# A change to a kernel

A Trainium2 kernel in Tile. Each change is traced through the code before it is run; then its result is given, and at the end why.

## The inputs

From the reference program:

~~~python
D_MODEL = 1024
BATCH = 1
SEQ = 1024
DEPTH = 1
CHUNK = 64
Q_BLOCK = 128
HEAD_DIM = 64
FOX_HEADS = 8
SB_HEADS = 8
FOX_WIDTH = FOX_HEADS * HEAD_DIM
SB_WIDTH = SB_HEADS * HEAD_DIM
MIX_WIDTH = FOX_WIDTH + SB_WIDTH
IN_SPLITS = (FOX_WIDTH, FOX_WIDTH, FOX_WIDTH, FOX_WIDTH, FOX_HEADS,
             SB_WIDTH, SB_WIDTH, SB_WIDTH, SB_WIDTH)
IN_WIDTH = 4 * FOX_WIDTH + FOX_HEADS + 4 * SB_WIDTH
DEEPNORM_ALPHA = (2.0 * DEPTH) ** 0.25
DEEPNORM_BETA = (8.0 * DEPTH) ** -0.25
LN_EPS = 1e-5
kernel_name = "hybrid_fox_stickbreaking_deepnorm_adaln"
_drawn_inputs = setup_inputs
def setup_inputs(seed: int = 0) -> dict:
    key = jax.random.key(seed)
    ks = jax.random.split(key, 16)
    x = jax.random.normal(ks[0], (BATCH, SEQ, D_MODEL), jnp.float32)
    c = jax.random.normal(ks[1], (BATCH, D_MODEL), jnp.float32)
    w_ada = jax.random.normal(ks[2], (DEPTH, D_MODEL, 3 * D_MODEL), jnp.float32) * (0.5 * D_MODEL ** -0.5)
    b_ada = 0.02 * jax.random.normal(ks[3], (DEPTH, 3 * D_MODEL), jnp.float32)
    col_scale = []
    for idx, w in enumerate(IN_SPLITS):
        is_value = idx in (2, 6)
        col_scale.append(jnp.full((w,), DEEPNORM_BETA if is_value else 1.0, jnp.float32))
    col_scale = jnp.concatenate(col_scale)
    w_in = jax.random.normal(ks[4], (DEPTH, D_MODEL, IN_WIDTH), jnp.float32) * (D_MODEL ** -0.5) * col_scale
    b_f = 2.0 + 0.5 * jax.random.normal(ks[5], (DEPTH, FOX_HEADS), jnp.float32)
    w_out = jax.random.normal(ks[6], (DEPTH, MIX_WIDTH, D_MODEL), jnp.float32) * (MIX_WIDTH ** -0.5) * DEEPNORM_BETA
    ln_g = 1.0 + 0.02 * jax.random.normal(ks[7], (DEPTH, D_MODEL), jnp.float32)
    ln_b = 0.02 * jax.random.normal(ks[8], (DEPTH, D_MODEL), jnp.float32)
    return {"x": x, "c": c, "w_ada": w_ada, "b_ada": b_ada, "w_in": w_in, "b_f": b_f,
            "w_out": w_out, "ln_g": ln_g, "ln_b": ln_b}
def setup_inputs(seed=0):
    import zlib
    import numpy as np
    out = dict(_drawn_inputs(seed))
    spreads = {}
    factors = {'b_ada': 8.0, 'b_f': 64.0, 'ln_g': 8.19, 'ln_b': 8.56}
    for name, (base, spread) in spreads.items():
        noise = np.random.default_rng([zlib.crc32(name.encode()), seed]).standard_normal(out[name].shape)
        drawn = base * np.exp(spread * noise) if base else spread * noise
        out[name] = __import__('jax').numpy.asarray(drawn.astype(out[name].dtype))
    for name, factor in factors.items():
        out[name] = (out[name] * factor).astype(out[name].dtype)
    return out
~~~

## The kernel

This version passes the check below.

~~~python
from contextlib import ExitStack
import concourse.bass as bass
import concourse.tile as tile
from concourse import mybir
from concourse.masks import make_identity
from concourse._compat import with_exitstack
F32 = mybir.dt.float32
F32R = mybir.dt.float32r
AF = mybir.ActivationFunctionType
ALU = mybir.AluOpType
P = 128
SEQ = 1024
D = 1024
NB = 8
NPAIR = 8
HD = 64
EPS = 1e-5
ALPHA = 2.0 ** 0.25
SCALE = HD ** -0.5
MASKED = -1.0e30
BIG = 3.0e38
@with_exitstack
def tile_hybrid_layer(
    ctx: ExitStack,
    tc: tile.TileContext,
    x: bass.AP,
    c_t: bass.AP,
    b_ss: bass.AP,
    b_gate: bass.AP,
    w_ss: bass.AP,
    w_gate: bass.AP,
    w_qkg: bass.AP,
    w_vf: bass.AP,
    w_v: bass.AP,
    b_f: bass.AP,
    w_out: bass.AP,
    ln_g: bass.AP,
    ln_b: bass.AP,
    out: bass.AP,
):
    nc = tc.nc
    cp = ctx.enter_context(tc.tile_pool(name="const", bufs=1))
    sb = ctx.enter_context(tc.tile_pool(name="sb", bufs=1))
    ps = ctx.enter_context(tc.tile_pool(name="ps", bufs=1, space=bass.MemoryType.PSUM))
    dr = ctx.enter_context(tc.tile_pool(name="dr", bufs=1, space=bass.MemoryType.DRAM))
    def big(tag, bufs, name, dt=F32, shape=None):
        return sb.tile(shape or [P, 1024], dt, tag=tag, bufs=bufs, name=name)
    def att_tile(name, dt=F32):
        return big("att", 6, name, dt)
    def pt_tile(name, dt=F32R, shape=None):
        return big("pt", 3, name, dt, shape or [P, 2, 1024])
    def acc_tile(name):
        return ps.tile([P, 512], F32, tag="acc", bufs=2, name=name)
    def pv_tile(name, which=0):
        return ps.tile([P, 512], F32, tag=f"pv{which}", bufs=1, name=name)
    def t_tile(name):
        return ps.tile([P, 512], F32, tag="T", bufs=2, name=name)
    def s_tile(name):
        return ps.tile([P, 2, 512], F32, tag="S", bufs=1, name=name)
    RING = 5
    WARM = (4, 1, 1, 1, 1)
    NORM_ON = {6: nc.vector, 7: nc.vector}
    FLOG = 8
    FROW = 16
    GATE = 20
    SPACE = 10
    BEHIND = 1
    def after(*instructions):
        stack = ExitStack()
        for i in instructions:
            stack.enter_context(tc.issue_after(i.ins))
        return stack
    ident = cp.tile([P, P], F32, tag="ident", name="ident")
    make_identity(nc, ident)
    causal = cp.tile([P, P], F32, tag="causal", name="causal")
    nc.gpsimd.memset(causal, 0.0)
    nc.gpsimd.affine_select(out=causal, in_=causal, pattern=[[-1, P]], base=0,
                            channel_multiplier=1, compare_op=ALU.is_ge, fill=MASKED)
    ones = cp.tile([P, 1], F32, tag="ones", name="ones")
    nc.gpsimd.memset(ones, 1.0)
    half = cp.tile([P, 1], F32R, tag="half", name="half")
    nc.gpsimd.memset(half.bitcast(F32), 0.5)
    qz = [[cp.tile([P, P], F32R, tag=f"qz{h}{b}", name=f"qz{h}{b}") for b in range(2)] for h in range(2)]
    for h in range(2):
        for t in qz[h]:
            nc.gpsimd.memset(t.bitcast(F32), 0.0)
    gate = cp.tile([P, D], F32, tag="gate", name="gate")
    mhalf = cp.tile([P, 1], F32, tag="mhalf", name="mhalf")
    nc.gpsimd.memset(mhalf, -0.5)
    y_dr = dr.tile([NPAIR, P, SEQ], F32, tag="y_dr", name="y_dr")
    wo_dr = dr.tile([2, NPAIR, P, D], F32, tag="wo_dr", name="wo_dr")
    f_dr = dr.tile([8, SEQ], F32, tag="f_dr", name="f_dr")
    def raw_tile(name):
        return sb.tile([P, 528], F32, tag="wraw", bufs=2, name=name)
    def ring_w(key):
        return [sb.tile([P, 528], F32R, tag=tag, bufs=RING, name=f"{tag}_{key}") for tag in ("whi", "wlo")]
    def fetch_w(key, src, n, scale=None, home=None):
        raw = raw_tile(f"raw_{key}")[:, :n]
        nc.sync.dma_start(raw, src)
        if scale is not None:
            nc.gpsimd.tensor_tensor(raw, raw, scale, op=ALU.mult)
        hi, lo = home or ring_w(key)
        nc.gpsimd.tensor_scalar(hi[:, :n], raw, 1.0, 1.0, op0=ALU.mult, op1=ALU.mult)
        nc.gpsimd.tensor_tensor(lo[:, :n], raw, hi.bitcast(F32)[:, :n], op=ALU.subtract)
        return hi, lo
    def fetch_half(p, m, h):
        return fetch_w(f"{p}_{m}_{h}", w_qkg[p, m, h], 512)
    def fetch_m(p, m):
        return [fetch_half(p, m, h) for h in range(2)]
    E = mybir.EngineType
    pe_order = tc.manual_schedule(engines={E.PE})
    pe_order.__enter__()
    start_order = tc.manual_schedule(engines={E.SP})
    start_order.__enter__()
    c_sb = cp.tile([P, NB], F32, tag="c_sb", name="c_sb")
    xt, wss_sb, late_x = [], [], []
    def load_x(t):
        if t == 6:
            late_x.append(pt_tile("x_67", F32))
        xi = att_tile(f"x_{t}") if t < 6 else late_x[0][:, t - 6, :]
        nc.sync.dma_start(xi, x[t * P:(t + 1) * P, :])
        xt.append(xi)
    def load_ss(kb):
        t = sb.tile([P, 2, D], F32, tag="v", bufs=3, name=f"wss_{kb}")
        for a in ((0, 1), (1, 2)) if kb < 6 else ((0, 2),):
            nc.sync.dma_start(t[:, a[0]:a[1], :], w_ss[kb, :, a[0]:a[1], :])
        wss_sb.append(t)
    bss_sb = cp.tile([P, NB, 2], F32, tag="bss", name="bss_sb")
    nc.scalar.dma_start(c_sb, c_t)
    nc.scalar.dma_start(bss_sb, b_ss)
    for t in range(2):
        load_x(t)
    nc.gpsimd.tensor_scalar_add(bss_sb[:, :, 0], bss_sb[:, :, 0], 1.0)
    cm = cp.tile([P, NB], F32, tag="cm", name="cm")
    sc = cp.tile([P, NB], F32, tag="sc", name="sc")
    nc.scalar.activation(cm, c_sb, AF.Sigmoid)
    nc.gpsimd.tensor_tensor(sc, cm, c_sb, op=ALU.mult)
    sc_all = s_tile("sc_all")
    def busy(n, acc, m=4):
        for _ in range(n):
            nc.tensor.matmul(acc.rearrange("p (a b) -> p a b", a=4)[:, :m, :], ident,
                             ident.rearrange("p (a b) -> p a b", a=1).to_broadcast([P, m, P]),
                             start=True, stop=True)
    busy(WARM[0], sc_all[:, 0, :])
    for kt in range(NB):
        nc.tensor.matmul(sc_all[:, kt // 4, kt % 4 * P:][:, :P], sc[:, kt:kt + 1].to_broadcast([P, P]), ident,
                         start=True, stop=True)
    powed = [None]
    def ln_finish(st, name):
        mv = sb.tile([P, 2], F32, tag="mv", bufs=3, name=f"mv_{name}")
        nc.vector.bn_aggr(mv, st)
        rs = sb.tile([P, 2], F32, tag="rs", bufs=3, name=f"rs_{name}")
        nc.gpsimd.tensor_scalar_add(rs[:, 0:1], mv[:, 1:2], EPS)
        powed[0] = nc.gpsimd.tensor_tensor(rs[:, 0:1], rs[:, 0:1], mhalf, op=ALU.pow)
        return mv, rs
    def ln_stats(src, name):
        st = sb.tile([P, 3, 6], F32, tag="st", bufs=3, name=f"st_{name}")[:, :2, :]
        nc.vector.bn_stats(st[:, 0, :], src[:, 0:512])
        nc.vector.bn_stats(st[:, 1, :], src[:, 512:1024])
        return ln_finish(st, name)
    u_hi = [big(f"u{kb}", 1, f"uh_{kb}", F32R) for kb in range(NB)]
    u_lo = [big(f"v{kb}", 1, f"ul_{kb}", F32R) for kb in range(NB)]
    modc = cp.tile([P, NB, 2], F32, tag="modc", name="modc")
    norm = {}
    def norm_stats(t):
        mv, rs = norm[t] = ln_stats(xt[t], f"a{t}")
        if t not in NORM_ON:
            nc.gpsimd.tensor_scalar(rs[:, 1:2], mv[:, 0:1], rs[:, 0:1], -1.0, op0=ALU.mult, op1=ALU.mult)
    def norm_x(t, a=0, b=D):
        mv, rs = norm[t]
        xs = xt[t][:, a:b]
        if t in NORM_ON:
            return NORM_ON[t].tensor_scalar(xs, xs, mv[:, 0:1], rs[:, 0:1], op0=ALU.subtract, op1=ALU.mult)
        return nc.scalar.activation(xs, xs, AF.Identity, scale=rs[:, 0:1], bias=rs[:, 1:2])
    turn_of = []
    def in_turn(make, *args):
        with after(*turn_of):
            turn_of[:] = [make(*args)]
        return turn_of[0]
    def mod_part(kb, i):
        w = wss_sb[kb][:, i, :].rearrange("p (a b) -> p a b", a=2)
        return nc.vector.tensor_tensor_reduce(out=w, in0=sc_all, in1=w, op0=ALU.mult, op1=ALU.add, scale=1.0,
                                              scalar=bss_sb[:, kb, i:i + 1], accum_out=modc[:, kb, i:i + 1])
    def mod_terms(kb, parts=(0, 1)):
        for i in parts:
            in_turn(mod_part, kb, i)
    xT = {}
    def u_turn(kb, a=0, b=512, tp=None, tiles=None):
        tp = xT[kb, a] = tp or t_tile(f"xT_{kb}_{a}")
        for t in tiles or range(a // P, b // P):
            nc.tensor.transpose(tp[:, t * P - a:t * P - a + P], xt[t][:, kb * P:(kb + 1) * P], ident)
    def u_round(kb, a=0, b=512):
        full = xT[kb, a][:, :b - a]
        nc.scalar.activation(u_hi[kb][:, a:b], full, AF.Identity, scale=modc[:, kb, 0:1], bias=modc[:, kb, 1:2])
        return nc.scalar.activation(full, full, AF.Identity, scale=modc[:, kb, 0:1], bias=modc[:, kb, 1:2])
    def u_split(kb):
        full = raw_tile(f"u_full_{kb}")[:, :512]
        psum = xT.pop((kb, 0))[:, :512]
        s, b = (modc[:, kb, i:i + 1] for i in range(2))
        nc.scalar.activation(u_hi[kb][:, :512], psum, AF.Identity, scale=s, bias=b)
        last = nc.scalar.activation(full, psum, AF.Identity, scale=s, bias=b)
        nc.gpsimd.tensor_tensor(u_lo[kb][:, :512], full, u_hi[kb].bitcast(F32)[:, :512], op=ALU.subtract)
        return last
    def u_rest(kb, a=0, b=512):
        return nc.vector.tensor_tensor(u_lo[kb][:, a:b], xT.pop((kb, a))[:, :b - a],
                                       u_hi[kb].bitcast(F32)[:, a:b], op=ALU.subtract)
    def evac_q(p, ch, acc, qst, heads):
        s = slice(ch * 512, ch * 512 + 512)
        for h in heads:
            r = slice(h * HD, h * HD + HD)
            o = slice((1 - h) * HD, (1 - h) * HD + HD)
            nc.scalar.activation(qst[h][r, s], acc[r, :], AF.Copy, scale=SCALE)
            nc.vector.scalar_tensor_tensor(qst[h][o, s], acc[r, :], SCALE, qst[h].bitcast(F32)[r, s],
                                           op0=ALU.mult, op1=ALU.subtract)
    def evac_k(p, ch, acc, kst, klo, heads):
        s = slice(ch * 512, ch * 512 + 512)
        for h in heads:
            r = slice(h * HD, h * HD + HD)
            o = slice((1 - h) * HD, (1 - h) * HD + HD)
            first = nc.scalar.copy(kst[h][r, s], acc[r, :])
            if ch == 1 and p in (2, 4, 6):
                key_casts[:] = [first]
            kf = kst[h].bitcast(F32)
            nc.sync.dma_start(kf[o, s], kf[r, s])
            last = nc.vector.tensor_tensor(klo[r, s], acc[r, :], kf[r, s], op=ALU.subtract)
        return first, last
    def evac_g(p, ch, acc, sg):
        s = slice(ch * 512, ch * 512 + 512)
        nc.scalar.activation(sg[:, s], acc, AF.Tanh, scale=0.5)
        nc.vector.scalar_tensor_tensor(sg[:, s], sg[:, s], 1.0, acc, op0=ALU.add, op1=ALU.mult)
    def m_step(acc, tiles, kt, ch):
        hi, lo = tiles[kt // 4]
        c = slice((kt % 4) * P, (kt % 4) * P + P)
        s = slice(ch * 512, ch * 512 + 512)
        nc.tensor.matmul(acc, hi[:, c], u_hi[kt][:, s], start=(kt == 0), stop=False)
        nc.tensor.matmul(acc, hi[:, c], u_lo[kt][:, s], start=False, stop=False)
        nc.tensor.matmul(acc, lo[:, c], u_hi[kt][:, s], start=False, stop=(kt == NB - 1))
    qst, kst, klo, sgt, vt = {}, {}, {}, {}, {}
    key_casts = []
    def make_q(p):
        qst[p] = [big("q", 4, f"q_{p}_{h}", F32R) for h in range(2)]
    def make_k(p):
        kst[p] = [big("k", 4, f"k_{p}_{h}", F32R) for h in range(2)]
        klo[p] = big("kl", 2, f"kl_{p}", F32R)
    def make_g(p):
        sgt[p] = big("sg", 2, f"sg_{p}")
    def evac_m(p, m, ch, acc, heads=(0, 1)):
        if m == 0:
            evac_q(p, ch, acc, qst[p], heads)
        elif m == 1:
            return evac_k(p, ch, acc, kst[p], klo[p], heads)
        else:
            evac_g(p, ch, acc, sgt[p])
    def gen_m(p, m):
        tiles = fetch_m(p, m)
        yield
        (make_q, make_k, make_g)[m](p)
        for ch in ((1, 0) if m == 2 and p >= 4 else (0, 1)):
            acc = acc_tile(f"m_{p}_{m}_{ch}")
            for kt in range(NB):
                m_step(acc, tiles, kt, ch)
                if kt == NB - 1:
                    evac_m(p, m, ch, acc)
                yield
    fsb = cp.tile([P, 8, NB], F32, tag="fsb", name="fsb")
    flf = cp.tile([P, 1 + 8 * NB], F32, tag="flf", name="flf")
    nc.gpsimd.memset(flf[:, 0:1], 0.0)
    later = cp.tile([P, 8, NB], F32, tag="later", name="later")
    nc.gpsimd.memset(later, 1.0)
    nc.gpsimd.memset(later[:, :, 0:1], 0.0)
    v_evacs = []
    def make_v(g):
        for p in (2 * g, 2 * g + 1):
            vt[p] = sb.tile([P, NB, 256], F32R, tag="v", bufs=3, name=f"v_{p}")
    def v_tile(g, t, acc, quarters):
        n = 264 if g == 1 else 256
        ts_ = slice(t * P, (t + 1) * P)
        for kt in range(NB):
            hi, lo = quarters[kt // 2]
            s = slice((kt % 2) * n, (kt % 2) * n + n)
            nc.tensor.matmul(acc[:, :n], u_hi[kt][:, ts_], hi[:, s], start=(kt == 0), stop=False)
            nc.tensor.matmul(acc[:, :n], u_lo[kt][:, ts_], hi[:, s], start=False, stop=False)
            nc.tensor.matmul(acc[:, :n], u_hi[kt][:, ts_], lo[:, s], start=False, stop=(kt == NB - 1))
            if kt in (1, 3, 5):
                yield
        for i in range(2):
            v4 = vt[2 * g + i].rearrange("p t (x c) -> p t x c", c=HD)
            a4 = acc[:, i * P:(i + 1) * P].rearrange("p (x c) -> p x c", c=HD)
            v_evacs.append(nc.scalar.copy(v4[:, t, 0::3, :], a4))
            v_evacs.append(nc.vector.tensor_tensor(v4[:, t, 1:3, :], a4, v4.bitcast(F32)[:, t, 0::3, :],
                                                   op=ALU.subtract))
        if g == 1:
            nc.vector.tensor_tensor(fsb[:, :, t], acc[:, 256:264], bf_sb, op=ALU.add)
        yield
    def gen_v(g, quarters=None, tiles=range(NB)):
        n = 264 if g == 1 else 256
        if quarters is None:
            quarters = []
            for h in range(4):
                src = w_vf[h] if g == 1 else w_v[g - (g > 1), h]
                quarters.append(fetch_w(f"v{g}_{h}", src, 2 * n))
        yield
        if g:
            make_v(g)
        for t in tiles:
            yield from v_tile(g, t, acc_tile(f"v_{g}_{t}"), quarters)
    def gen_forget():
        ff = fsb.rearrange("p h t -> p (h t)")
        ab = cp.tile([P, 64], F32, tag="fab", name="fab")
        lf = flf[:, 1:]
        nc.vector.scalar_tensor_tensor(ab, ff, -1.0, ff, op0=ALU.mult, op1=ALU.max)
        nc.scalar.activation(ab, ab, AF.Exp, scale=-1.0)
        nc.scalar.activation(ab, ab, AF.Ln, bias=1.0)
        for _ in range(FLOG):
            yield
        with after(*lows):
            nc.vector.scalar_tensor_tensor(lf, ff, 0.0, ab, op0=ALU.min, op1=ALU.subtract)
        pre = ff
        nc.vector.tensor_tensor_scan(pre, flf[:, 0:64], later.rearrange("p h t -> p (h t)"), initial=0.0,
                                     op0=ALU.add, op1=ALU.mult)
        for _ in range(FROW):
            yield
        scratch = att_tile("fscratch")
        tri, fr = scratch[:, :P], scratch[:64, P:2 * P]
        nc.gpsimd.memset(tri, 1.0)
        nc.gpsimd.affine_select(out=tri, in_=tri, pattern=[[1, P]], base=0,
                                channel_multiplier=-1, compare_op=ALU.is_ge, fill=0.0)
        fp = t_tile("fcum")[:, :64]
        nc.tensor.matmul(fp, tri, lf, start=True, stop=False)
        nc.tensor.matmul(fp, ones.to_broadcast([P, P]), pre, start=False, stop=True)
        fc = cp.tile([P, 64], F32, tag="fab", name="fc")
        nc.scalar.activation(fc, fp, AF.Copy, scale=-1.0)
        yield
        yield
        ft = t_tile("frow")[:64, :P]
        nc.tensor.transpose(ft, fc, ident)
        nc.scalar.copy(fr, ft)
        nc.sync.dma_start(f_dr.rearrange("h (t p) -> (h t) p", p=P), fr)
        yield
    fb = {}
    def load_fb(hh):
        fb[hh] = att_tile(f"fb_{hh}")
        nc.scalar.dma_start(fb[hh], f_dr[hh:hh + 1, :].to_broadcast([P, SEQ]))
    st_w, st_pt = {}, {}
    zq = {}
    turn = [0, 0]
    def att_query(u):
        p, h, i = u
        zq[u] = z = qz[h][turn[h] % 2]
        turn[h] += 1
        r = slice(h * HD, h * HD + HD)
        nc.scalar.copy(z[r, :], qst[p][h].bitcast(F32)[r, i * P:i * P + P])
    masks, scaled, lows = [], [], []
    def att_causal(u):
        p, h, i = u
        if p >= 4:
            if not masks:
                masks.append(pv_tile("causal_ps", 1)[:, :P])
                nc.vector.tensor_copy(masks[0], causal)
            f = fb[2 * (p - 4) + h]
            dg = slice(i * P, i * P + P)
            nc.vector.tensor_tensor(f[:, dg], f[:, dg], masks[0], op=ALU.add)
    def att_scores(u, following):
        p, h, i = u
        z = zq.pop(u)
        ke = (i + 1) * P
        ns = 1 if ke <= 512 else 2
        w = ke // ns
        qs = slice(i * P, i * P + P)
        if p >= 4:
            f = fb[2 * (p - 4) + h]
        S = s_tile(f"S_{p}_{h}_{i}")
        for s in range(ns):
            ks = slice(s * w, s * w + w)
            nc.tensor.matmul(S[:, s, :w], qst[p][h][:, qs], kst[p][h][:, ks], start=True, stop=False)
            nc.tensor.matmul(S[:, s, :w], z, klo[p][:, ks], start=False, stop=True)
        v3 = lambda a: a[:, :ke].rearrange("p (a b) -> p a b", a=ns)
        if p >= 4:
            a = att_tile(f"a_{p}_{h}_{i}")
            nm = sb.tile([P, 1], F32, tag="nm", bufs=4, name=f"nm_{p}_{h}_{i}")
            l = sb.tile([P, 1], F32, tag="l", bufs=4, name=f"l_{p}_{h}_{i}")
            with after(*lows):
                nc.vector.tensor_tensor_reduce(out=v3(a), in0=S[:, :ns, :w], in1=v3(f),
                                               op0=ALU.add, op1=ALU.min, scale=-1.0, scalar=BIG,
                                               accum_out=nm)
            if following:
                att_causal(following)
            nc.scalar.activation(a[:, :ke], a[:, :ke], AF.Exp, scale=-1.0, bias=nm, accum_out=l)
            nc.vector.reciprocal(l, l)
            scaled[:] = [*scaled[-3:],
                         nc.gpsimd.tensor_scalar(a[:, :ke], a[:, :ke], l, 1.0, op0=ALU.mult, op1=ALU.mult)]
            st_w[u] = a
        else:
            kp = att_tile(f"kp_{p}_{h}_{i}")
            be = att_tile(f"be_{p}_{h}_{i}")
            with after(*key_casts):
                nc.scalar.activation(v3(kp), S[:, :ns, :w], AF.Sigmoid, scale=-1.0)
            key_casts.clear()
            last_act = nc.scalar.activation(v3(be), S[:, :ns, :w], AF.Sigmoid)
            lo = max(ke - 512, 0)
            rv = kp[:, lo:ke][:, ::-1]
            last_dve = nc.vector.tensor_tensor_scan(rv, rv, floor[:, :ke - lo], initial=0.0,
                                                    op0=ALU.mult, op1=ALU.max)
            if lo:
                rv = kp[:, :lo][:, ::-1]
                last_dve = nc.vector.tensor_tensor_scan(rv, rv, floor[:, P:P + 1].to_broadcast([P, lo]),
                                                        initial=kp[:, lo:lo + 1], op0=ALU.mult, op1=ALU.max)
            nc.gpsimd.tensor_tensor(be[:, :ke - 1], be[:, :ke - 1], kp[:, 1:ke], op=ALU.mult)
            nc.gpsimd.memset(be[:, ke - 1:ke], 0.0)
            st_w[u] = be
            return last_act, last_dve
    def att_transpose(u, between=()):
        p, h, i = u
        a = st_w.pop(u)
        j, qo = i // 2, (i % 2) * P
        for g in range((i // 4) + 1):
            n = min(4, i + 1 - 4 * g)
            if (p, h, j, g) not in st_pt:
                st_pt[p, h, j, g] = pt_tile(f"pt_{p}_{h}_{j}_{g}", F32R, [P, 2, 4, 256])
            hi, lo = (st_pt[p, h, j, g][:, x] for x in range(2))
            tp = t_tile(f"T_{p}_{h}_{i}_{g}")
            for b in range(n):
                kb = 4 * g + b
                nc.tensor.transpose(tp[:, b * P:(b + 1) * P], a[:, kb * P:(kb + 1) * P], ident)
            t3 = tp[:, :n * P].rearrange("p (a b) -> p a b", a=n)
            nc.scalar.copy(hi[:, :n, qo:qo + P], t3)
            lows[:] = [nc.vector.tensor_tensor(lo[:, :n, qo:qo + P], t3, hi.bitcast(F32)[:, :n, qo:qo + P],
                                               op=ALU.subtract)]
            while between:
                att_pv(*between.pop(0))
    y_last, summed = [], []
    def att_pv(p, h, j):
        acc = pv_tile(f"pv_{p}_{h}_{j}")
        last = 2 * j + 1
        acc2 = acc.rearrange("p (a b) -> p a b", a=2)
        for kb in range(last + 1):
            pt = st_pt[p, h, j, kb // 4][:, :, kb % 4]
            q0 = P if kb == last else 0
            nc.tensor.matmul(acc2[:, :, q0:], vt[p][:, kb, h * P:(h + 1) * P], pt[:, :, q0:],
                             start=(kb == 0), stop=(kb == last))
        if p < 4:
            summed.append((acc, p, h, j))
        else:
            att_sum(acc, p, h, j)
    def att_sum(acc, p, h, j):
        r = slice(h * HD, h * HD + HD)
        o = slice((1 - h) * HD, (1 - h) * HD + HD)
        qs = slice(j * 256, j * 256 + 256)
        ty = sb.tile([P, 512], F32, tag="ty", bufs=2, name=f"ty_{p}_{h}_{j}")
        tm, yt = ty[:, :256], ty[:, 256:]
        nc.scalar.copy(tm[r, :], acc[o, :256])
        nc.vector.tensor_tensor(yt[r, :], acc[r, :256], tm[r, :], op=ALU.add)
        nc.vector.tensor_tensor(yt[r, :], acc[r, 256:], yt[r, :], op=ALU.add)
        nc.gpsimd.tensor_tensor(yt[r, :], yt[r, :], sgt[p][r, qs], op=ALU.mult)
        if p == NPAIR - 1:
            if not y_last:
                y_last.extend([big("sg", 2, "y7h", F32R), big("kl", 2, "y7l", F32R)])
            yh, yl = y_last
            nc.scalar.copy(yh[r, qs], yt[r, :])
            nc.gpsimd.tensor_tensor(yl[r, qs], yt[r, :], yh.bitcast(F32)[r, qs], op=ALU.subtract)
        else:
            nc.sync.dma_start(y_dr[p, r, qs], yt[r, :])
    def chain(gens):
        for g in gens:
            yield from g
    def beside(main, side):
        for x_ in main:
            next(side, None)
            yield
        for _ in side:
            pass
    START = ((0, 0), (0, 1), (0, 2), (1, 0), (1, 1))
    NW = 4
    xt_early = t_tile("xT_early")
    acc0 = [t_tile("st_q0"), acc_tile("st_k0"), acc_tile("st_g0"), pv_tile("st_q1"), pv_tile("st_k1", 1)]
    raw_w, split, split_at, used, early_w = {}, {}, {}, [0], []
    raws = []
    def start_raw(n):
        if used[0] % 2 == 0:
            raws.append(big("qk"[len(raws) // 4], 4, f"raws_{len(raws)}"))
        a = used[0] % 2 * 512
        used[0] += n
        return raws[-1][:, a:a + n * 512]
    def load_w4(kb, n=1):
        raw = start_raw(n).rearrange("p (m c) -> p m c", m=NW)
        src = w_qkg.rearrange("p m h k c -> (p m) h k c")[0:NW, kb // 4, :, kb % 4 * P:(kb % 4 + n) * P]
        nc.sync.dma_start(raw, src.rearrange("m k c -> k m c"))
        for d in range(n):
            raw_w["k", kb + d] = raw[:, :, d * P:(d + 1) * P]
    def load_w1(h, raw=None):
        raw = start_raw(1) if raw is None else raw
        nc.sync.dma_start(raw, w_qkg[START[NW][0], START[NW][1], h])
        raw_w["h", h] = raw.rearrange("p (m c) -> p m c", m=4)
    def start_split(key):
        if key[0] == "h" or key[1] < 3:
            hi, lo = ring_w("st" + key[0] + str(key[1]))
        else:
            if key[1] == 3:
                early_w.append(pt_tile("hw_34"))
            elif key[1] == 5:
                early_w.append(pt_tile("hw_56"))
            home = (early_w[-1][:, (key[1] - 3) % 2, :] if key[1] < 7 else big("sg", 2, "hw_7", F32R))
            hi, lo = home[:, :512], home[:, 512:]
        split[key] = hi, lo
        h3, l3 = (t[:, :512].rearrange("p (m c) -> p m c", m=4) for t in (hi, lo))
        split_at[key] = (nc.scalar.copy(h3, raw_w[key]),
                         nc.gpsimd.tensor_tensor(l3, raw_w[key], h3.bitcast(F32), op=ALU.subtract))
    def start_steps(ns, accs, kb, a=0, b=512, parts=(0, 1), ends=None):
        first, last = ends or (kb == 0, kb == NB - 1)
        s = slice(a, b)
        w = {}
        for n in ns:
            hi, lo = split[("k", kb) if n < NW else ("h", kb // 4)]
            at = n if n < NW else kb % 4
            w[n] = hi[:, at * P:at * P + P], lo[:, at * P:at * P + P]
        if 0 in parts:
            for i in range(2):
                for n in ns:
                    nc.tensor.matmul(accs[n], w[n][i], u_hi[kb][:, s], start=(first and i == 0), stop=False)
        if 1 in parts:
            for n in ns:
                nc.tensor.matmul(accs[n], w[n][0], u_lo[kb][:, s], start=False, stop=last)
    for t in range(2, 4):
        load_x(t)
    load_ss(0)
    load_w4(0)
    load_ss(1)
    load_w4(1)
    load_w1(0)
    load_ss(2)
    load_w4(2)
    load_ss(3)
    load_w4(3)
    load_w1(1)
    for t in range(4):
        norm_stats(t)
        if t:
            norm_x(t - 1)
    FIRST = 256
    norm_x(3, 0, FIRST)
    mod_terms(0)
    for t in range(4):
        u_turn(0, tp=xt_early, tiles=(t,))
        u_turn(1, tp=acc0[NW], tiles=(t,))
        busy(WARM[1 + t], acc0[NW - 1], 4 if t < 2 else 2)
    start_split(("k", 0))
    rounded = u_split(0)
    mod_terms(1)
    with after(rounded):
        norm_x(3, FIRST, D)
    with after(rounded):
        start_split(("k", 1))
    load_ss(4)
    load_w4(4, 2)
    for p in range(2):
        make_q(p)
        make_k(p)
    ALL = range(NW + 1)
    v0_w, v0_raw = {}, {}
    spare = big("sg", 2, "v0_w2", F32R)
    v0_home = {2: (spare[:, :512], spare[:, 512:]),
               3: [sb.tile([P, 512], F32R, tag="ty", bufs=2, name=f"v0_w3_{x}") for x in range(2)]}
    def v0_load(n):
        if n == 0:
            home = sb.tile([P, 4, 512], F32R, tag="v", bufs=3, name="v0_home")
            v0_home.update({m: (home[:, 2 * m], home[:, 2 * m + 1]) for m in range(2)})
        v0_raw[n] = start_raw(1)
        nc.sync.dma_start(v0_raw[n], w_v[0, n])
    def v0_split(n):
        hi, lo = v0_w[n] = v0_home[n]
        nc.scalar.copy(hi, v0_raw[n])
        nc.gpsimd.tensor_tensor(lo, v0_raw[n], hi.bitcast(F32), op=ALU.subtract)
    for kb in range(NB):
        last = kb == NB - 1
        if last:
            start_steps(ALL[:2], acc0, kb)
            for n in range(2):
                evac_m(*START[n], 0, acc0[n])
            start_steps(ALL[2:], acc0, kb)
            break
        start_steps(ALL[:4], acc0, kb, parts=(0,))
        if kb == 0:
            u_turn(2, tp=xt_early)
        elif kb > 1:
            u_turn(kb + 1, tp=xt_early)
        with after(*split_at["k", kb + 1][:1] if kb < 2 else ()):
            rounded = u_split(kb + 1) if kb == 0 else u_round(kb + 1)
        if kb == 0:
            with after(rounded):
                start_split(("h", 0))
            mod_terms(2)
        else:
            parts = range(2 if kb + 2 < NB else 0)
            late = kb in (3, 4)
            mod_terms(kb + 2, () if late else parts[:1])
            rest = in_turn(u_rest, kb + 1)
            mod_terms(kb + 2, parts if late else parts[1:])
        if kb == 0:
            start_steps(ALL[:4], acc0, kb, parts=(1,))
        elif kb == 1:
            start_steps(ALL[:4], acc0, kb, parts=(1,))
            for k in range(2):
                start_steps(ALL[4:], acc0, k)
        else:
            start_steps(ALL[4:], acc0, kb, parts=(0,))
            start_steps(ALL, acc0, kb, parts=(1,))
        if kb == 2:
            start_split(("h", 1))
        elif kb < 2:
            start_split(("k", kb + 2))
        elif kb + 2 < NB:
            with after(rounded):
                for k in ((4, 5) if kb == 3 else (kb + 2,)):
                    start_split(("k", k))
        if kb + 5 < NB:
            load_ss(kb + 5)
            if kb == 0:
                load_w4(6, 2)
        if kb == 2:
            for n in range(2):
                v0_load(n)
            load_x(4)
            for n in range(2, 4):
                v0_load(n)
            for t in range(5, NB):
                load_x(t)
        if kb == 5:
            with after(*split_at["k", NB - 1]):
                for n in range(4):
                    v0_split(n)
            norm_stats(4)
            norm_stats(5)
            norm_x(4)
        if kb == 6:
            with after(rest):
                for t in (6, 7):
                    norm_stats(t)
            make_v(0)
    wg = {}
    def load_gate(kt):
        wg[kt] = att_tile(f"wg_{kt}")
        nc.sync.dma_start(wg[kt], w_gate[kt])
    def gate_term(kt, h):
        s = slice(h * 512, h * 512 + 512)
        if kt == 0:
            nc.vector.tensor_scalar(gate[:, s], wg[kt][:, s], sc[:, 0:1], None, op0=ALU.mult)
        else:
            nc.vector.scalar_tensor_tensor(gate[:, s], wg[kt][:, s], sc[:, kt:kt + 1], gate[:, s],
                                           op0=ALU.mult, op1=ALU.add)
    def gen_gate():
        b = att_tile("bg")
        nc.sync.dma_start(b, b_gate.to_broadcast([P, D]))
        for _ in range(GATE):
            yield
        parts = []
        for h in range(2):
            s = slice(h * 512, h * 512 + 512)
            hi, lo = (t[:, :512] for t in ring_w(f"gate_{h}"))
            nc.gpsimd.tensor_scalar(hi, gate[:, s], 1.0, 1.0, op0=ALU.mult, op1=ALU.mult)
            nc.gpsimd.tensor_tensor(lo, gate[:, s], hi.bitcast(F32), op=ALU.subtract)
            parts.append((hi, lo))
            for _ in range(4):
                yield
        for h in range(2):
            s = slice(h * 512, h * 512 + 512)
            gp = t_tile(f"gate_{h}")
            for i, part in enumerate(parts[h]):
                nc.tensor.matmul(gp, half.to_broadcast([P, P]), part, start=(i == 0), stop=(i == 1))
            nc.vector.scalar_tensor_tensor(gate[:, s], b[:, s], 0.5, gp, op0=ALU.mult, op1=ALU.add)
            yield
            yield
    def late_round(kb):
        u_turn(kb, 512, 1024)
        return u_round(kb, 512, 1024), u_rest(kb, 512, 1024)
    make_g(0)
    late_acc = s_tile("st_late")
    def v_first(t, acc):
        for _ in v_tile(0, t, acc, v0_w):
            pass
    v_first(0, late_acc[:, 0, :])
    with after(*v_evacs):
        for t in (5, 6, 7):
            norm_x(t)
    v_first(1, t_tile("v_0_1"))
    for kt in range(4):
        load_gate(kt)
    v_first(2, late_acc[:, 1, :])
    with after(*late_round(0)):
        evac_m(*START[2], 0, acc0[2])
    rounded = late_round(1)
    v_first(3, acc_tile("v_0_3"))
    acc1 = [late_acc[:, 0, :], late_acc[:, 1, :], acc_tile("st_g0b")]
    evacs = [(3, 0), (3, 1), (4, 0), (4, 1)]
    for kb in range(NB):
        if kb + 2 < NB:
            rounded = late_round(kb + 2)
        start_steps(range(3), acc1, kb, 512, 1024)
        if kb < NB - 1:
            with after(rounded[1]):
                gate_term(kb, 0)
                gate_term(kb, 1)
        if kb < 4:
            load_gate(kb + 4)
        if kb < len(evacs):
            n, h = evacs[kb]
            with after(*rounded):
                evac_m(*START[n], 0, acc0[n], (h,))
    v0_w.update((n, fetch_w(f"v0_{n}b", w_v[0, n], 512)) for n in (2, 3))
    held = att_tile("st_held")
    first = nc.scalar.copy(held[:, :512], acc1[0])
    last = nc.vector.tensor_copy(held[:, 512:], acc1[1])
    with after(first, last):
        evac_m(*START[2], 1, acc1[2])
    with after(last):
        gate_term(NB - 1, 0)
        gate_term(NB - 1, 1)
    floor = pv_tile("floor", 1)
    nc.vector.memset(floor[:, P:], 0.0)
    nc.vector.tensor_copy(floor[:, :P], ident[:, ::-1])
    def gen_rest():
        accs = {n: acc_tile(f"st_{n}b") for n in (3, 4)}
        order_of = {3: (3, 4, 5, 6, 7, 0, 1, 2), 4: range(NB)}
        for n in (3, 4):
            for j, kb in enumerate(order_of[n]):
                start_steps((n,), accs, kb, 512, 1024, ends=(j == 0, j == NB - 1))
                if j == NB - 1:
                    evac_m(*START[n], 1, accs[n])
                yield
    bf_sb = cp.tile([P, 8], F32, tag="bf", name="bf_sb")
    nc.sync.dma_start(bf_sb, b_f.to_broadcast([P, 8]))
    start_order.__exit__(None, None, None)
    wo = {}
    def load_wo(pr):
        hi = big(f"u{pr}", 1, f"woh_{pr}", F32R)
        lo = big(f"v{pr}", 1, f"wol_{pr}", F32R)
        nc.sync.dma_start(hi.bitcast(F32), wo_dr[0, pr])
        nc.sync.dma_start(lo.bitcast(F32), wo_dr[1, pr])
        wo[pr] = (hi, lo)
    def gen_split_out():
        for pr in range(NPAIR):
            for h in range(2):
                s = slice(h * 512, h * 512 + 512)
                with after(*scaled[BEHIND:BEHIND + 1]):
                    hi, lo = fetch_w(f"o{pr}_{h}", w_out[pr * P:(pr + 1) * P, s], 512, gate[:, s])
                nc.sync.dma_start(wo_dr[0, pr, :, s], hi.bitcast(F32)[:, :512])
                nc.sync.dma_start(wo_dr[1, pr, :, s], lo.bitcast(F32)[:, :512])
                for _ in range(SPACE):
                    yield
    lgb = {}
    def load_ln():
        lgb[0] = sb.tile([P, 2, D], F32, tag="v", bufs=3, name="lngb")
        nc.sync.dma_start(lgb[0][:, 0, :], ln_g.to_broadcast([P, D]))
        nc.sync.dma_start(lgb[0][:, 1, :], ln_b.to_broadcast([P, D]))
    y_t = {}
    def load_y(t):
        ts_ = slice(t * P, (t + 1) * P)
        for p0, n in ((0, 4), (4, 3)):
            raw = raw_tile(f"yr_{t}_{p0}")[:, :n * P]
            nc.sync.dma_start(raw.rearrange("p (a q) -> p a q", q=P),
                              y_dr[p0:p0 + n, :, ts_].rearrange("a p q -> p a q"))
            hi, lo = y_t[t, p0 // 4] = ring_w(f"y_{t}_{p0}")
            nc.gpsimd.tensor_scalar(hi[:, :n * P], raw, 1.0, 1.0, op0=ALU.mult, op1=ALU.mult)
            nc.gpsimd.tensor_tensor(lo[:, :n * P], raw, hi.bitcast(F32)[:, :n * P], op=ALU.subtract)
    o_acc = {}
    OUT_ORDER = (6, 7, 4, 5, 2, 3, 0, 1)
    def groups(t):
        return ((0, 512), (512, 832), (832, 1024)) if t == OUT_ORDER[-1] else ((0, 512), (512, 1024))
    def o_step(t, h, pr):
        if pr == 0:
            o_acc[t, h] = (t_tile if h == 2 else acc_tile)(f"o_{t}_{h}")
        acc = o_acc[t, h]
        if pr == NPAIR - 1:
            yh, yl = (v[:, t * P:(t + 1) * P] for v in y_last)
        else:
            yh, yl = (v[:, pr % 4 * P:][:, :P] for v in y_t[t, pr // 4])
        hi, lo = wo[pr]
        s = slice(*groups(t)[h])
        acc = acc[:, :s.stop - s.start]
        nc.tensor.matmul(acc, yh, hi[:, s], start=(pr == 0), stop=False)
        nc.tensor.matmul(acc, yl, hi[:, s], start=False, stop=False)
        nc.tensor.matmul(acc, yh, lo[:, s], start=False, stop=(pr == NPAIR - 1))
    res = {}
    def o_half(t, h):
        ts_ = slice(t * P, (t + 1) * P)
        s = slice(*groups(t)[h])
        ng = len(groups(t))
        if h == 0:
            xr = big("k", 4, f"xr_{t}")
            nc.sync.dma_start(xr, x[ts_, :])
            res[t] = (att_tile(f"r_{t}"), xr, sb.tile([P, 3, 6], F32, tag="st", bufs=3, name=f"st_b{t}")[:, :ng, :])
        r, xr, st = res[t]
        last = t == OUT_ORDER[-1]
        acc = o_acc[t, h][:, :s.stop - s.start]
        to = acc if last else r[:, s]
        nc.vector.scalar_tensor_tensor(to, xr[:, s], ALPHA, acc, op0=ALU.mult, op1=ALU.add)
        nc.vector.bn_stats(st[:, h, :], to)
        if h == ng - 1:
            mv, rs = ln_finish(st, f"b{t}")
            cuts = [slice(*g) for g in groups(t)]
            mid = [o_acc[t, j][:, :c.stop - c.start] if last else r[:, c] for j, c in enumerate(cuts)]
            def first(j):
                nc.vector.scalar_tensor_tensor(mid[j], mid[j], mv[:, 0:1], lgb[0][:, 0, cuts[j]],
                                               op0=ALU.subtract, op1=ALU.mult)
            def second(j):
                nc.vector.scalar_tensor_tensor(r[:, cuts[j]], mid[j], rs[:, 0:1], lgb[0][:, 1, cuts[j]],
                                               op0=ALU.mult, op1=ALU.add)
                (nc.scalar if j == 2 else nc.sync).dma_start(out[ts_, cuts[j]], r[:, cuts[j]])
            if not last:
                for j in range(2):
                    first(j)
                    second(j)
                return
            for j in (1, 0, 2):
                first(j)
            c = cuts[1]
            nc.scalar.activation(r[:, c], mid[1], AF.Copy, scale=rs[:, 0:1])
            nc.gpsimd.tensor_tensor(r[:, c], r[:, c], lgb[0][:, 1, c], op=ALU.add)
            nc.sync.dma_start(out[ts_, c], r[:, c])
            for j in (0, 2):
                second(j)
    def gen_out_first(t):
        for h in range(2):
            for pr in range(NPAIR - 1):
                o_step(t, h, pr)
                yield
    def gen_out_last(t):
        for h in range(2):
            o_step(t, h, NPAIR - 1)
            o_half(t, h)
            yield
    def gen_out(t):
        for h in range(len(groups(t))):
            for pr in range(NPAIR):
                o_step(t, h, pr)
                if pr == NPAIR - 1:
                    o_half(t, h)
                yield
    def gen_last_g(p):
        tiles = fetch_m(p, 2)
        yield
        make_g(p)
        accs = {ch: acc_tile(f"m_{p}_2_{ch}") for ch in (1, 0)}
        for n in range(NB):
            for kt, ch in ([(0, 1 - n), (1, 1 - n)] if n < 2 else [(n, 1), (n, 0)]):
                m_step(accs[ch], tiles, kt, ch)
                if ch == 1 or n == 1 and kt == 0:
                    yield
            if n == NB - 1:
                for ch in (1, 0):
                    evac_m(p, 2, ch, accs[ch])
            load_wo(n)
            yield
    fillers = chain([
        beside(chain([gen_rest(), gen_v(0, v0_w, range(4, NB)), gen_m(1, 2)]), gen_gate()),
        gen_m(2, 0), gen_m(2, 1), gen_v(1),
        beside(chain([gen_m(2, 2), gen_m(3, 0), gen_m(3, 1), gen_m(3, 2)]), gen_forget()),
        gen_m(4, 0), gen_m(4, 1), gen_v(2),
        beside(chain([gen_m(4, 2), gen_m(5, 0), gen_m(5, 1), gen_m(5, 2),
                      gen_m(6, 0), gen_m(6, 1), gen_v(3), gen_m(6, 2),
                      gen_m(7, 0), gen_m(7, 1)]), gen_split_out()),
        gen_last_g(7),
    ])
    FILL = (52, 72, 68, 68, 72, 72, 58, 16)
    LEAD = 2
    LAG = 2
    W0 = 100.0
    OUT0 = 4
    TAIL = (2, 2, 2, 2, 2, 2, 4, 4, 4, 4, 8)
    G7 = 6
    HELD = {4: (1, 1), 5: (0, 0), 6: (1, 0), 10: (0, 1)}
    FIRST_UNITS = 5
    YLOAD = (6, 9, 12, 14, 16)
    done = [0]
    def fill(want):
        while done[0] < want:
            done[0] += 1
            next(fillers, None)
    def order(p):
        if p == 0:
            return [(p, h, i + d) for i in (0, 4) for h in range(2) for d in range(4)]
        if p < 4:
            return [(p, h, i) for h in range(2) for i in range(NB)]
        if p < NPAIR - 1:
            return [(p, h, i) for h in range(2) for i in reversed(range(NB))]
        return [(p, h, i + d) for i in reversed(range(0, NB, 2)) for h in range(2) for d in (1, 0)]
    units = [u for p in range(NPAIR) for u in order(p)]
    want = [0.0]
    for p in range(NPAIR):
        size = [W0 + u[2] + 1 for u in order(p)]
        if p == 0:
            size[:FIRST_UNITS] = [1.5 * w for w in size[:FIRST_UNITS]]
        if p == NPAIR - 1:
            size = [1] * G7 + [0] * (16 - G7)
        for w in size:
            for _ in range(2):
                want.append(want[-1] + FILL[p] * w / (2 * sum(size)))
    want += [want[-1]] * 16
    seen = set()
    ready = []
    LAST = 16 * (NPAIR - 1)
    tail = chain([gen_out_first(6), gen_out_last(6)] + [gen_out(t) for t in OUT_ORDER[1:]])
    fill(4)
    def weights_turn(k):
        if LAG <= k < len(units) + LAG:
            u = units[k - LAG]
            att_transpose(u, ready)
            seen.add(u)
            if (u[0], u[1], u[2] ^ 1) in seen:
                ready.append((u[0], u[1], u[2] // 2))
        while k >= len(units) + LAG and ready:
            att_pv(*ready.pop(0))
    def scores_turn(k):
        if k < len(units):
            if k == 16 * 4 - 1:
                load_fb(0)
                load_fb(1)
            if k == 0:
                att_query(units[0])
            issued = att_scores(units[k], units[k + 1] if k + 1 < len(units) else None)
            if k == 16 * 4 - 1:
                att_causal(units[k + 1])
            if k in HELD:
                m, h = HELD[k]
                with after(*issued):
                    evac_m(0, m, 1, held[:, m * 512:(m + 1) * 512], (h,))
            with after(*(issued or ())):
                while summed:
                    att_sum(*summed.pop(0))
            if k + 1 < len(units):
                att_query(units[k + 1])
            p, h, i = units[k]
            if 4 <= p < NPAIR - 1 and i == 0:
                load_fb(2 * (p - 4) + h + 2)
    for k in range(len(units) + LAG + 1):
        if k < 16 * 4:
            weights_turn(k)
            scores_turn(k)
        else:
            scores_turn(k)
            fill(want[2 * k + LEAD + 1])
            weights_turn(k)
        fill(want[2 * k + LEAD + 2])
        if k >= LAST + OUT0:
            for _ in range(TAIL[min(k - LAST - OUT0, len(TAIL) - 1)]):
                next(tail, None)
        if k == LAST:
            load_y(6)
            load_ln()
        for i, d in enumerate(YLOAD):
            if k == LAST + d:
                load_y(OUT_ORDER[i + 1])
    for t in OUT_ORDER[1 + len(YLOAD):]:
        load_y(t)
    for _ in tail:
        pass
    pe_order.__exit__(None, None, None)
_OUTS = [((1024, 1024), 'float32')]
def _layout(i):
    import numpy as np
    w_ada, b_ada, w_in, w_out = (np.asarray(i[k])[0] for k in ('w_ada', 'b_ada', 'w_in', 'w_out'))
    a = {}
    a['x'] = np.asarray(i['x'])[0]
    a['c_t'] = np.asarray(i['c']).reshape(8, 128).T
    a['b_ss'] = np.stack([b_ada[1024:2048].reshape(8, 128), b_ada[:1024].reshape(8, 128)], 2).transpose(1, 0, 2)
    a['b_gate'] = b_ada[None, 2048:]
    ss = np.stack([w_ada[:, 1024:2048], w_ada[:, :1024]], 0).reshape(2, 1024, 8, 128)
    a['w_ss'] = ss.transpose(2, 3, 0, 1)
    a['w_gate'] = w_ada[:, 2048:].reshape(8, 128, 1024)
    base = {'q': (2056, 0), 'k': (2568, 512), 'v': (3080, 1024), 'g': (3592, 1536)}
    def cols(n, p):
        o = base[n][p // 4] + (p % 4) * 128
        return w_in[:, o:o + 128]
    m = np.stack([np.stack([cols(n, p) for n in 'qkg'], 0) for p in range(8)], 0)
    a['w_qkg'] = m.reshape(8, 3, 2, 4, 128, 128).transpose(0, 1, 2, 4, 3, 5).reshape(8, 3, 2, 128, 512)
    def quarter(w):
        n = w.shape[1]
        return w.reshape(4, 2, 128, n).transpose(0, 2, 1, 3).reshape(4, 128, 2 * n)
    v = [np.concatenate([cols('v', 2 * g), cols('v', 2 * g + 1)], 1) for g in range(4)]
    a['w_vf'] = quarter(np.concatenate([v[1], w_in[:, 2048:2056]], 1))
    a['w_v'] = np.stack([quarter(v[g]) for g in (0, 2, 3)], 0)
    a['b_f'] = np.asarray(i['b_f'])
    a['w_out'] = np.concatenate([w_out[512:], w_out[:512]], 0)
    a['ln_g'] = np.asarray(i['ln_g'])
    a['ln_b'] = np.asarray(i['ln_b'])
    return a
def kernel(**inputs):
    import numpy as _np
    import concourse.bacc as _bacc
    import concourse.tile as _tile
    from concourse import mybir as _mybir
    from concourse.bass_utils import run_bass_kernel_spmd as _run
    nc = _bacc.Bacc("TRN2", target_bir_lowering=False, num_devices=1, dynamic_dma_scratch_size=2048)
    arrays, args = {}, []
    for name, v in _layout(inputs).items():
        a = _np.ascontiguousarray(v)
        arrays[f"in_{name}_dram"] = a
        args.append(nc.dram_tensor(f"in_{name}_dram", a.shape, _mybir.dt.from_np(a.dtype), kind="ExternalInput").ap())
    for i, (shape, dtype) in enumerate(_OUTS):
        dt = _mybir.dt.from_np(_np.dtype(dtype))
        args.append(nc.dram_tensor(f"out_{i}_dram", shape, dt, kind="ExternalOutput").ap())
    with _tile.TileContext(nc, schedule_with_timeline_sim=True) as tc:
        tile_hybrid_layer(tc, *args)
    r = _run(nc, [arrays], core_ids=[0])
    return r.results[0]["out_0_dram"].reshape(1, 1024, 1024)
~~~

## The check

Each version is built for the chip and then run in the instruction-level simulator with its race detector on. The run must end, and the outputs must be finite and agree with the reference within bounds. A version can fail by a data race, a semaphore race, a deadlock, NaN or inf, wrong values, a read of memory that it has not written, or a refusal by the build. The simulator fills memory that was never written with NaN and refuses most reads of bytes that still belong to an earlier tile. Tile gives a tile its slot at its first write; tiles of one tag take their slots in the order in which the code first writes them, while other ready work may be reordered; a deadlock over slots is found when the kernel is built.

## Change 1, to the kernel above

~~~diff
--- before.py
+++ after.py
@@ -254,6 +254,7 @@
     def gen_m(p, m):
         tiles = fetch_m(p, m)
         yield
+        yield
         (make_q, make_k, make_g)[m](p)
         for ch in ((1, 0) if m == 2 and p >= 4 else (0, 1)):
             acc = acc_tile(f"m_{p}_{m}_{ch}")
@@ -299,6 +300,7 @@
             for h in range(4):
                 src = w_vf[h] if g == 1 else w_v[g - (g > 1), h]
                 quarters.append(fetch_w(f"v{g}_{h}", src, 2 * n))
+        yield
         yield
         if g:
             make_v(g)
@@ -838,17 +840,17 @@
     def gen_last_g(p):
         tiles = fetch_m(p, 2)
         yield
+        yield
         make_g(p)
         accs = {ch: acc_tile(f"m_{p}_2_{ch}") for ch in (1, 0)}
         for n in range(NB):
             for kt, ch in ([(0, 1 - n), (1, 1 - n)] if n < 2 else [(n, 1), (n, 0)]):
                 m_step(accs[ch], tiles, kt, ch)
-                if ch == 1 or n == 1 and kt == 0:
-                    yield
             if n == NB - 1:
                 for ch in (1, 0):
                     evac_m(p, 2, ch, accs[ch])
             load_wo(n)
+            yield
             yield
     fillers = chain([
         beside(chain([gen_rest(), gen_v(0, v0_w, range(4, NB)), gen_m(1, 2)]), gen_gate()),
~~~

### Trace

1. Hunks in order.
   - `gen_m`: a second `yield` between `fetch_m` and the `make_*` call. This touches the timing of tags q, k, kl, sg, acc and whi/wlo.
   - `gen_v`: a second `yield` before `make_v`. This touches tags v and acc.
   - `gen_last_g`: a second `yield` before `make_g`; the yields inside the `kt` loop go; a second one follows `load_wo(n)`. This touches sg, acc and u0..u7/v0..v7.

   No shape, operand or instruction changes, only where filler work falls among the attention units.

2. Does the chain still finish? `fill` makes at most sum(FILL) = 52+72+68+68+72+72+58+16 = 478 calls.
   - `beside` yields once per main yield.
   - New lengths: `gen_rest` 16, `gen_v(0)` over 4 tiles 2+16 = 18, `gen_m` 18, full `gen_v` 34, `gen_last_g` 2+16 = 18 (formerly 1+2+1+6+8 = 18).
   - Ends: 52 after (1,2); 70, 88, 122 after v(1); 194 after (3,2); 212, 230, 264 after v(2); 282, 300, 318, 336; 354, 372; 406 after v(3); 424; 442, 460; 478.

   Call 478 is the last bare yield. `load_wo(7)` runs in call 477, so no work is lost.

3. Are q and k traced before `att_query` and `att_scores` of each pair? Before the query in turn 16p-1, the calls made are 124, 192, 260, 332, 404, 462 for p = 2..7. The k evacuations end at 88, 176, 230, 318, 372, 460. All fit, p = 7 with two calls spare.

4. Values v.
   - p = 0 needs tiles 4 and 5 at turn 12, with 44 calls made; they end at call 26.
   - p = 2 needs v(1) by 122, against 124 before its first query.
   - v(2) ends at 264, after the 260 mark, but the first PV of p = 4 is in turn 68, after `fill(want[139])`: 260 + 72·581.5/1672 = 285.04, so 286 calls.
   - v(3) ends at 406; the first PV of p = 6 is in turn 100 with 425 calls made.

5. Gates sg. (4,2) is complete at 282 against 286, (6,2) at 424 against 425; both even evacuate channel 1 first, which is what the first sum reads. For p = 7, call 461 fetches, 462 is empty, and trip n runs in call 463+2n. `evac_m(p, 2, ch, accs[ch])` is therefore in call 477. The first reader is `att_sum` for (7,0,3): units 112 and 113 are both transposed by turn 115, and the PV is popped in `weights_turn(116)`. Just before it, `fill(want[235])` has 462 + 11·16/12 = 476.67, hence 477 calls. The write is traced before the read, by one call.

6. The tail: `o_step` reads `wo[pr]` first in turn 116, after `fill(want[236])` = 478. All eight entries exist. A rounding of 478 to slightly less still reaches call 478, since the loop tests `done[0] < want`. The two acc tiles of `gen_last_g` are evacuated before `o_6_0` asks for one.

7. Can later makers deadlock over slots? PE order is manual, so a new tile must not need a release traced far behind its own PE users.
   - v_3 takes v_0's slot at call 91, about turn 23; the last PV of p = 0 is turn 18.
   - v(2) starts writing at call 233, turn 56, after p = 2's last PV at turn 50.
   - v(3) starts at call 375, about turn 88, against p = 4's at turn 82.
   - Delay helps each of these, and q, k and kl likewise.
   - y7h needs sg_6, last summed at turn 114, and sg_7 is first written before it.

8. Weight ring, five slots: the m_7_2 pair is fetched in turn 110, y_6 at turn 112 and y_7 at 118; the m_7_2 readers end in call 477, turn 116. Enough slots free in order.

9. `load_wo(0)` in call 463 replaces u0 while `m_step` with kt 0, channel 0 is traced in call 465. Is that a race or a cycle? The slot's release depends on every accessor, so the DMA waits. Between the two calls lies only `weights_turn(111)`, at most a PV or so, with two ty slots; the later matmuls need nothing from that DMA. That interleaving existed before, in slightly different form.

10. Side generators: `gen_split_out` needs 160 advances and has 196; `gen_forget` has 72 and ends long before `load_fb(0)` in turn 63; `gen_gate` has 52 for 32. The wo_dr writes precede the `load_wo` reads.

11. Nothing found fails. The riskiest access is the sgt[7] read in turn 116, closed by `fill(want[2 * k + LEAD + 1])` reaching 477. The totals meet 478 exactly. The forecast is a pass.

Verdict before the run: it passes the check (chance of passing: 91 in 100).

### Result

The version passed the check. It also gave the right result on a Trainium2 chip.

## Why change 1 passed

A near version read memory that it had not written, or went out of bounds:

~~~text
RuntimeError: Attempt to read data for sbuf tensor sg_7_6497 (id: 799) accessed memory that's potentially conflicting with
  - sg_6_5828 (line 47, id: 705)
~~~

From that version to this one:

~~~diff
--- before.py
+++ after.py
@@ -845,12 +845,11 @@
         accs = {ch: acc_tile(f"m_{p}_2_{ch}") for ch in (1, 0)}
         for n in range(NB):
-            for j, (kt, ch) in enumerate([(0, 1 - n), (1, 1 - n)] if n < 2 else [(n, 1), (n, 0)]):
+            for kt, ch in ([(0, 1 - n), (1, 1 - n)] if n < 2 else [(n, 1), (n, 0)]):
                 m_step(accs[ch], tiles, kt, ch)
-                if j == 0:
-                    yield
             if n == NB - 1:
                 for ch in (1, 0):
                     evac_m(p, 2, ch, accs[ch])
             load_wo(n)
+            yield
             yield
     fillers = chain([
~~~

The weakest place is the read of `sgt[7]`. `evac_m(p, 2, ch, accs[ch])` writes it through `evac_g`, and `att_sum` for (7,0,3) reads it in `weights_turn(116)`. Just before that, `fill(want[2 * k + LEAD + 1])` evaluates `want[235]` = 462 + 11·16/12 = 476.67, so 477 filler calls are made.

Here `gen_last_g` fetches in call 461 and passes 462 empty. It runs all of trip n in call 463+2n, because no `yield` stands between the two `m_step` calls. Trip 7, with its evacuation, is call 477: written, then read.

The near version yielded after the first `m_step` of each trip (`if j == 0:`). That split trip n over calls 463+2n and 464+2n and moved the evacuation to 478. Call 478 runs only in the next `fill`, after `weights_turn(116)`, so the code reads `sg_7` before it writes it. The message names `sg_7` read over memory of `sg_6`, which fits. Why those bytes are `sg_6`'s is not printed.

Both versions yield twice per trip; only where the yields stand differs. The rule, from the code and the message: a tile must be written in traced order before its first read. The chip run of this version gave the right result; the near version on a chip is not run.

The trace in hindsight. The forecast was right. Step 5 decided it: 477 calls made, evacuation in call 477, a margin of none, and the near version's one-call delay fails exactly there. Step 7 is false in its call numbers. "v(2) starts writing at call 233": `make_v` runs then, but the first write to `vt` is in the fourth call of the first tile, 236. "v(3) starts at call 375": first write 378. "v_3 takes v_0's slot at call 91": a slot comes at first write, call 94. Each is three calls later, so the order against the last PVs still holds. Step 8 rested on an uncounted claim, "Enough slots free in order", and step 7 on "q, k and kl likewise"; the pass settles both for the build and simulator.

To carry over. When yields move inside a generator that a call budget drives, recount which call holds each tile's first write and how many calls are made before its first read, even if the total number of yields stays the same.
